# A change to a kernel

A Trainium2 kernel in raw Bass for eight cores. Each change is traced through the code before it is run; then its result is given, and at the end why.

## The inputs

From the reference program:

~~~python
D_MODEL = 1024
BATCH = 8
SEQ = 4096
DEPTH = 1
GRID_W = 64
CTX_LEN = 256
FOURIER_WIDTH = D_MODEL // 2
FOURIER_GROUPS = 4
FOURIER_GROUP_DIM = FOURIER_WIDTH // FOURIER_GROUPS
LRU_WIDTH = D_MODEL
LRU_HEADS = 8
LRU_HEAD_DIM = LRU_WIDTH // LRU_HEADS
LRU_CONV_W = 4
LRU_C = 8.0
N_DIR = 2
D_FF = 2816
N_MOD = 6
RMS_EPS = 1e-6
IN_WIDTH = FOURIER_WIDTH + 2 * LRU_WIDTH + 2 * D_MODEL
def setup_inputs(seed: int = 0) -> dict:
    key = jax.random.key(seed)
    ks = jax.random.split(key, 24)
    f32 = jnp.float32
    L, D, R, F = DEPTH, D_MODEL, LRU_WIDTH, FOURIER_WIDTH
    def nrm(k, shape, scale):
        return jax.random.normal(k, shape, f32) * scale
    a_target = jax.random.uniform(ks[12], (L, N_DIR, R), f32, 0.9, 0.999)
    sig = a_target ** (1.0 / LRU_C)
    lru_lambda = jnp.log(sig) - jnp.log1p(-sig)
    return {
        "x": nrm(ks[0], (BATCH, SEQ, D), 1.0),
        "c": nrm(ks[1], (BATCH, D), 1.0),
        "ctx": nrm(ks[2], (BATCH, CTX_LEN, D), 1.0),
        "c_ctx": nrm(ks[3], (D,), 1.0),
        "mod_w": nrm(ks[4], (L, D, N_MOD * D), 0.5 * D ** -0.5),
        "mod_b": nrm(ks[5], (L, N_MOD * D), 0.02),
        "norm1_g": 1.0 + nrm(ks[6], (L, D), 0.02),
        "norm2_g": 1.0 + nrm(ks[7], (L, D), 0.02),
        "w_in": nrm(ks[8], (L, D, IN_WIDTH), D ** -0.5),
        "lru_conv_w": nrm(ks[9], (L, LRU_CONV_W, R), LRU_CONV_W ** -0.5),
        "lru_conv_b": nrm(ks[10], (L, R), 0.02),
        "lru_ga_w": nrm(ks[11], (L, N_DIR, LRU_HEADS, LRU_HEAD_DIM, LRU_HEAD_DIM), LRU_HEAD_DIM ** -0.5),
        "lru_ga_b": nrm(ks[13], (L, N_DIR, R), 0.02),
        "lru_gx_w": nrm(ks[14], (L, N_DIR, LRU_HEADS, LRU_HEAD_DIM, LRU_HEAD_DIM), LRU_HEAD_DIM ** -0.5),
        "lru_gx_b": nrm(ks[15], (L, N_DIR, R), 0.02),
        "lru_lambda": lru_lambda,
        "w_fourier": nrm(ks[16], (L, F, D), F ** -0.5),
        "w_lru_out": nrm(ks[17], (L, R, D), R ** -0.5),
        "w_o": nrm(ks[18], (L, D, D), D ** -0.5),
        "ffn_w_up": nrm(ks[19], (L, D, 2 * D_FF), D ** -0.5),
        "ffn_conv_w": nrm(ks[20], (L, 3, 3, 2 * D_FF), 1.0 / 3.0),
        "ffn_conv_b": nrm(ks[21], (L, 2 * D_FF), 0.02),
        "ffn_w_down": nrm(ks[22], (L, D_FF, D), D_FF ** -0.5),
        "final_g": 1.0 + nrm(ks[23], (D,), 0.02),
    }
~~~

## The kernel

This version passes the check below. Parts that the changes do not touch are left out, as marked.

~~~python
import itertools
import numpy as np
import ml_dtypes
import concourse.bass as bass
import concourse.mybir as mybir
from concourse.bass_utils import run_bass_kernel_spmd
AF = mybir.ActivationFunctionType
ALU = mybir.AluOpType
F32 = mybir.dt.float32
BF16 = mybir.dt.bfloat16
SB_BASE = 16640
SB_END = 229344
NTOK = 4096
D = 1024
NCTX = 256
DFF = 2816
EPS = 1e-6
YSCALE = float(1.0 / np.sqrt(4096.0 * 128.0))
NB = 8
class Q:
    def __init__(self, e, passed):
        self.e = e
        self.passed = passed
    def wait_ge(self, sem, v):
        if v > 0 and self.passed.get(sem, 0) < v:
            self.passed[sem] = v
            self.e.wait_ge(SEM[sem], v)
SEM = {}
def build_program():
    nc = bass.Bass("TRN2", target_bir_lowering=False)
    def din(name, shape, dt=F32):
        return nc.dram_tensor(name, list(shape), dt, kind="ExternalInput").ap()
# ... lines 33 to 61 left out
    out_d = nc.dram_tensor("out", [NTOK, D], F32, kind="ExternalOutput").ap()
    win_s = nc.dram_tensor("win_s", [18, 128, 2048], BF16, kind="Internal").ap()
    wf_s = nc.dram_tensor("wf_s", [4, 128, 1024], BF16, kind="Internal").ap()
    wr_s = nc.dram_tensor("wr_s", [4, 128, 2048], BF16, kind="Internal").ap()
    wo_s = nc.dram_tensor("wo_s", [4, 128, 2048], BF16, kind="Internal").ap()
    wu_s = nc.dram_tensor("wu_s", [22, 128, 2048], BF16, kind="Internal").ap()
    wd_s = nc.dram_tensor("wd_s", [2, 128, 22, 512], BF16, kind="Internal").ap()
    x1_s = nc.dram_tensor("x1_s", [NTOK, D], F32, kind="Internal").ap()
    ps = [nc.alloc_psum_tensor(f"ps{i}", [128, 512], F32) for i in range(8)]
    class Alloc:
        def __init__(self, off):
            self.off = off
        def __call__(self, name, shape, dtype):
            n = 2 if dtype == BF16 else 4
            for d in shape[1:]:
                n *= d
            off, self.off = self.off, self.off + (n + 63) // 64 * 64
            assert self.off <= SB_END, (name, self.off)
            return nc.alloc_sbuf_tensor_at(name, list(shape), dtype, offset=off)
# ... lines 81 to 98 left out
    FBQ = sb("FBQ", [128, 44, 4], F32)
    I32 = sb("I32", [128, 32], BF16)
    small = sb("small", [128, 64], F32)
    SEL = sb("SEL", [2, 128], F32)
    EPS_AP = sb("EPS_AP", [128, 1], F32)
    QUARTER = sb("QUARTER", [128, 1], F32)
    G2ROW = sb("G2ROW", [128, D], F32)
    FGROW = sb("FGROW", [128, D], F32)
# ... lines 107 to 109 left out
    GA = sb("GA", [128, 2048], BF16)
    GX = sb("GX", [128, 2048], BF16)
    DYN = (sb.off + 63) // 64 * 64
    ZX_OFF = DYN
    Y_OFF = ZX_OFF + 65664
    ZF_OFF = Y_OFF + 32768
    T_OFF = ZF_OFF + 32768
    ZX = Alloc(ZX_OFF)("ZX", [128, 8, 4100], BF16)
    Y = Alloc(Y_OFF)("Y", [128, 4, 4096], BF16)
    ZF = Alloc(ZF_OFF)("ZF", [128, 32, 512], BF16)
# ... lines 120 to 134 left out
    for n in names:
        SEM[n] = nc.alloc_semaphore(name=n)
    passed = {k: {} for k in ("pe", "act", "dve", "pool", "sp")}
    def stage(pe=None, act=None, dve=None, pool=None, sp=None):
        with nc.Block() as block:
            if pe:
                @block.tensor
                def _(e):
                    pe(Q(e, passed["pe"]))
            if act:
                @block.scalar
                def _(e):
                    act(Q(e, passed["act"]))
            if dve:
                @block.vector
                def _(e):
                    dve(Q(e, passed["dve"]))
            if pool:
                @block.gpsimd
                def _(e):
                    pool(Q(e, passed["pool"]))
            if sp:
                @block.sync
                def _(e):
                    sp(Q(e, passed["sp"]))
    def act_norm_stats(q, i, xt, junk):
        e, sc = q.e, small[:, (2 * i) % 64:(2 * i) % 64 + 2]
        e.activation(out=junk[:], in_=xt, func=AF.Square, accum_out=sc[:, 0:1]).then_inc(SEM["n_sum"], 1)
        q.wait_ge("n_sum", i + 1)
        e.activation(out=sc[:, 1:2], in_=sc[:, 0:1], func=AF.Sqrt, bias=EPS_AP[:, 0:1], scale=1.0 / D).then_inc(SEM["n_rms"], 1)
    def dve_norm_scale(q, i, xt, xs):
        e, sc = q.e, small[:, (2 * i) % 64:(2 * i) % 64 + 2]
        q.wait_ge("n_rms", i + 1)
        e.reciprocal(out=sc[:, 1:2], in_=sc[:, 1:2]).then_inc(SEM["n_rcp"], 1)
        q.wait_ge("n_rcp", i + 1)
        q.wait_ge("n_tr", 2 * (i - 1))
        e.tensor_scalar(out=xs[i % 2][:], in0=xt, scalar1=sc[:, 1:2], scalar2=None, op0=ALU.mult).then_inc(SEM["n_xs"], 1)
    def pe_norm_transpose(q, i, xs, banks):
        e = q.e
        q.wait_ge("n_xs", i + 1)
        for half in range(2):
            q.wait_ge("n_eva" if half == 0 else "n_evd", i)
            for c in range(4):
                kc = half * 4 + c
                ins = e.transpose(ps[banks[half]][:, c * 128:(c + 1) * 128], xs[i % 2][:, kc * 128:(kc + 1) * 128], identf[:])
            ins.then_inc(SEM["n_tr"], 1)
    def act_norm_evict(q, i, scol, bcol, dst, bank):
        q.wait_ge("n_tr", 2 * i + 1)
        for kc in range(4):
            ins = q.e.activation(out=dst(kc), in_=ps[bank][:, kc * 128:(kc + 1) * 128], func=AF.Identity,
                                 bias=bcol[:, kc:kc + 1], scale=scol[:, kc:kc + 1])
        ins.then_inc(SEM["n_eva"], 1)
    def dve_norm_evict(q, i, scol, bcol, dst, bank):
        q.wait_ge("n_tr", 2 * i + 2)
        for kc in range(4, 8):
            ins = q.e.tensor_scalar(out=dst(kc), in0=ps[bank][:, (kc - 4) * 128:(kc - 3) * 128], scalar1=scol[:, kc:kc + 1],
                                    scalar2=bcol[:, kc:kc + 1], op0=ALU.mult, op1=ALU.add)
        ins.then_inc(SEM["n_evd"], 1)
    al = Alloc(ZX_OFF)
    MW = al("MW", [128, 8, 6144], BF16)
    MROW = Alloc(ZF_OFF)("MROW", [2, 6144], F32)
    al = Alloc(T_OFF)
    MBROW = al("MBROW", [2, 6144], F32)
    CV = al("CV", [128, 8, 2], F32)
    SCB = al("SCB", [128, 8, 2], BF16)
    FGT = al("FGT", [2, D], F32)
# ... lines 201 to 203 left out
    def sp_mod(q):
        e = q.e
        for dst, src in ((identf, idf_d), (identb, idb_d), (cc, cc_d), (n1g, n1g_d), (n2g, n2g_d), (lcw, lcw_d), (lcb, lcb_d),
                         (gab, gab_d), (gxb, gxb_d), (cneg, lam_d), (I32, i32_d), (FBQ, fbq_d)):
            e.dma_start(out=dst[:], in_=src).then_inc(SEM["consts"], 16)
        e.dma_start(out=CV[:], in_=cvec_d).then_inc(SEM["modin"], 16)
        e.dma_start(out=MBROW[:], in_=modb_d).then_inc(SEM["modin"], 16)
        q.wait_ge("sel", 3)
        e.dma_start(out=FGT[0:1, :], in_=fg_d).then_inc(SEM["fgt"], 16)
    def pool_mod(q):
        e = q.e
        for i in range(6):
            e.dma_start(out=MW[:, :, i * 1024:(i + 1) * 1024], in_=modw_v[:, :, i * 1024:(i + 1) * 1024]).then_inc(SEM[f"mw{i}"], 16)
        e.dma_start(out=GA[:], in_=ga_d).then_inc(SEM["gates"], 16)
        e.dma_start(out=GX[:], in_=gx_d).then_inc(SEM["gates"], 16)
        for m in range(18):
            e.dma_start(out=win_s[m].rearrange("p (kc c) -> p kc c", c=256), in_=win_v[m]).then_inc(SEM[f"cv_win{m // 4}"], 16)
    def act_mod(q):
        e = q.e
        q.wait_ge("modin", 32)
        e.activation(out=SCB[:], in_=CV[:], func=AF.Silu).then_inc(SEM["silu"], 1)
        for r, row in enumerate((G1ROW, G2ROW, FGROW)):
            for hc in range(2):
                q.wait_ge("rowmm", 2 * r + hc + 1)
                e.activation(out=row[:, hc * 512:(hc + 1) * 512], in_=ps[3 + hc][:], func=AF.Copy).then_inc(SEM["rowcp"], 1)
        q.wait_ge("consts", 192)
        e.activation(out=cneg[:], in_=cneg[:], func=AF.Exp, scale=-1.0).then_inc(SEM["lamt"], 1)
        q.wait_ge("lamt", 1)
        e.activation(out=cneg[:], in_=cneg[:], func=AF.Ln, bias=1.0).then_inc(SEM["lamt"], 1)
# ... lines 233 to 252 left out
    def dve_mod(q):
# ... lines 254 to 273 left out
        q.wait_ge("lamt", 2)
        e.tensor_scalar(out=cnegh[:], in0=cneg[:], scalar1=-4.0, scalar2=None, op0=ALU.mult).then_inc(SEM["lamt"], 1)
        q.wait_ge("lamt", 3)
        e.tensor_scalar(out=cneg[:], in0=cneg[:], scalar1=-8.0, scalar2=None, op0=ALU.mult)
# ... lines 278 to 280 left out
    XA = [Alloc(Y_OFF + i * 16384)(f"XA{i}", [128, 4, D], F32) for i in range(2)]
    al = Alloc(T_OFF)
    WA = al("WA", [128, 6, 8, 256], BF16)
    HL = [al(f"HL{i}", [128, 8, 512], BF16) for i in range(2)]
    JUNK = al("JUNK", [128, D], BF16)
    XS = [al(f"XS{i}", [128, D], F32) for i in range(2)]
    ZXC = Alloc(ZF_OFF)("ZXC", [128, 8, 260], BF16)
    al = Alloc(ZX_OFF)
# ... lines 289 to 294 left out
    def ctx_dst(j):
        return lambda kc: HL[0][:, kc, j * 128:(j + 1) * 128]
    def gate_slot(h):
        return h // 2, 4 + h // 2, slice((h % 2) * 256, (h % 2) * 256 + 256)
    def sp_ctx(q):
        e = q.e
        e.dma_start(out=XA[0][:, 0:2, :], in_=ctx_d.rearrange("(j p) d -> p j d", p=128)).then_inc(SEM["ctx"], 16)
        q.wait_ge("cv_win0", 64)
        q.wait_ge("cv_win1", 64)
        e.dma_start(out=WA[:].rearrange("p m kc c -> p m (kc c)"), in_=win_s[0:6].rearrange("m p f -> p m f")).then_inc(SEM["wa"], 16)
# ... lines 305 to 384 left out
    def pool_ctx(q):
        q.wait_ge("c_u", 32)
        q.e.tensor_copy(out=kUB[:], in_=kU[:]).then_inc(SEM["c_ub"], 1)
    stage(pe_ctx, act_ctx, dve_ctx, pool_ctx, sp_ctx)
    x_v = x_d.rearrange("(b j p) d -> b p j d", p=128, j=4)
    N_A = 2
    def a_dst(blk, j):
        return lambda kc: HL[blk % 2][:, kc, j * 128:(j + 1) * 128]
    def sp_a(q):
        for blk in range(NB):
            if blk >= 2:
                q.wait_ge("n_xs", N_A + 4 * (blk - 2) + 4)
            q.e.dma_start(out=XA[blk % 2][:], in_=x_v[blk]).then_inc(SEM[f"xa{blk % 2}"], 16)
    def pe_a_prep(q, blk, j):
        pe_norm_transpose(q, N_A + 4 * blk + j, XS, (0, 1))
# ... lines 400 to 482 left out
    def pool_a(q):
# ... lines 484 to 494 left out
        for hc in range(2):
            for m in range(11):
                e.dma_start(out=wd_s[hc][:, 2 * m:2 * m + 2, :], in_=wd_v[hc][:, 2 * m:2 * m + 2, :]).then_inc(SEM["cv_wd"], 16)
    stage(pe_a, act_a, dve_a, pool_a, sp_a)
    al = Alloc(T_OFF)
    CSB = [al(f"CSB{i}", [128, 16, 512], BF16) for i in range(3)]
    PQB = [al(f"PQB{i}", [128, 512], BF16) for i in range(2)]
    CS2 = al("CS2", [128, 32, 2], BF16)
    def sp_f(q):
        e = q.e
        e.dma_start(out=CS2[:], in_=cs2_d).then_inc(SEM["cst"], 16)
        for r in range(16):
            if r >= 3:
                q.wait_ge("f_mm", 4 * (r - 2))
            e.dma_start(out=CSB[r % 3][:], in_=cs_d[r // 2, r % 2]).then_inc(SEM[f"cs{r % 3}"], 16)
# ... lines 510 to 545 left out
        def mirror(ev):
            kb, g = ev // 4, ev % 4
            k0, s0 = kb * 256, 1 if kb == 0 else 0
            lo, hi = 4096 - k0 - 255, 4096 - k0 - s0
            q.wait_ge("f_cc", ev + 1)
            e.activation(out=Y[:, g, lo:hi + 1][:, ::-1], in_=ps[5 + 2 * (ev % 2)][:, s0:256], func=AF.Copy, scale=YSCALE).then_inc(SEM["f_ya"], 1)
# ... lines 552 to 565 left out
    def dve_f(q):
        e = q.e
        for ev in range(32):
            kb, g = ev // 4, ev % 4
            q.wait_ge("f_cc", ev + 1)
            e.tensor_scalar(out=Y[:, g, kb * 256:kb * 256 + 256], in0=ps[4 + 2 * (ev % 2)][:, 0:256], scalar1=YSCALE, scalar2=None, op0=ALU.mult).then_inc(SEM["f_yd"], 1)
        for g in range(4):
            ev = 32 + g
            q.wait_ge("f_cc", ev + 1)
            e.tensor_scalar(out=Y[:, g, 2048:2049], in0=ps[4 + 2 * (ev % 2)][:, 0:1], scalar1=YSCALE, scalar2=None, op0=ALU.mult).then_inc(SEM["f_yd"], 1)
    stage(pe_f, act_f, dve_f, None, sp_f)
    al = Alloc(ZF_OFF)
    LU = al("LU", [128, 4096], F32)
    LUB = al("LUB", [128, 4096], BF16)
    LH1 = al("LH1", [128, 4096], F32)
    LSET = [(al(f"LR{i}", [128, 1024], F32), al(f"LI{i}", [128, 1024], F32), al(f"LA{i}", [128, 1024], F32)) for i in range(3)]
    LHB = al("LHB", [128, 1024], F32)
    LCAR = al("LCAR", [128, 16], F32)
    LDG = al("LDG", [128, 2, 4, 128], BF16)
    TH, TW, NH = 1024, 512, 4
    def dirs(h):
        return (0, 1) if h % 2 == 0 else (1, 0)
    def quarters(d):
        return list(range(NH)) if d == 0 else list(range(NH - 1, -1, -1))
    def conv_order(h):
        return list(range(NH)) if h == 0 else quarters(dirs(h - 1)[1])
    def segs(h):
        return [(di, d, oi, hf) for di, d in enumerate(dirs(h)) for oi, hf in enumerate(quarters(d))]
    def conv_at(h, hf):
        return 4 * h + conv_order(h).index(hf)
    def pe_l_conv(q, h, pos):
        e, hf = q.e, conv_order(h)[pos]
        q.wait_ge("l_dg", h + 1)
        q.wait_ge("zxpad", 2)
        for s in range(2):
            ti = 2 * hf + s
            c = 8 * h + 2 * pos + s
            q.wait_ge("l_u", c - 3)
            for k in range(4):
                ins = e.matmul(ps[4 + c % 4][:], lhsT=LDG[:, h % 2, k, :], rhs=ZX[:, h, ti * TW + k:ti * TW + k + TW], start=k == 0, stop=k == 3)
            ins.then_inc(SEM["l_cmm"], 1)
    def act_l_conv(q, h, pos):
        e, hf = q.e, conv_order(h)[pos]
        if h > 0:
            q.wait_ge("l_bu", 8 * (h - 1) + 4 + pos + 1)
        for s in range(2):
            ti = 2 * hf + s
            c = 8 * h + 2 * pos + s
            q.wait_ge("l_cmm", c + 1)
            q.wait_ge("l_ub", 4 * (h - 1) + 4)
            e.activation(out=LU[:, ti * TW:(ti + 1) * TW], in_=ps[4 + c % 4][:], func=AF.Identity, bias=lcb[:, h:h + 1]).then_inc(SEM["l_u"], 1)
# ... lines 617 to 714 left out
        def diag(h):
            q.wait_ge("l_cmm", 8 * (h - 1))
            e.tensor_tensor(out=LDG[:, h % 2], in0=identb[:].unsqueeze(1).broadcast_to([128, 4, 128]),
                            in1=lcw[:, h, :].unsqueeze(2).broadcast_to([128, 4, 128]), op=ALU.mult).then_inc(SEM["l_dg"], 1)
        def cast(h, pos):
            hf = conv_order(h)[pos]
            q.wait_ge("l_u", 8 * h + 2 * pos + 2)
            if h > 0:
                q.wait_ge("l_gmm", 4 * (8 * (h - 1) + 4 + pos) + 4)
            e.tensor_copy(out=LUB[:, hf * TH:(hf + 1) * TH], in_=LU[:, hf * TH:(hf + 1) * TH]).then_inc(SEM["l_ub"], 1)
# ... lines 725 to 731 left out
    al = Alloc(ZF_OFF)
    XQ = [al(f"XQ{i}", [128, D], F32) for i in range(6)]
    HLB = [al(f"HLB{i}", [128, 8, 512], BF16) for i in range(2)]
    MG = al("MG", [128, 8, 512], BF16)
    GT = [al(f"GT{i}", [128, 512], F32) for i in range(2)]
    XSB = [al(f"XSB{i}", [128, D], F32) for i in range(2)]
    JUNKB = al("JUNKB", [128, D], BF16)
    NSB = min(8, (SB_END - al.off) // 4096)
    assert NSB >= 6, NSB
    RB = [al(f"rb{i}", [128, 2048], BF16) for i in range(NSB)]
    al = Alloc(ga_off)
    SG = [al(f"SG{i}", [128, 512], F32) for i in range(4)]
    N_B = N_A + 32
# ... lines 745 to 750 left out
    NPB = len(panels)
    b_src = {"win": win_s, "wf": wf_s, "wr": wr_s, "wo": wo_s}
    def xq_slot(kind, blk, j):
        order = j if (kind == "norm" and blk == 0) else (4 + 8 * (blk - 1) + j if kind == "norm" else 8 + 8 * blk + j)
        if kind == "res" and blk == 7:
            order = 4 + 8 * 7 + j
        return order
    def sp_b(q):
# ... lines 759 to 781 left out
        def store(blk, j):
            o = xq_slot("res", blk, j)
            q.wait_ge("b_x1", 8 * blk + 2 * j + 2)
            stores[o % 6] += 1
            for rp in range(2):
                for cp in range(2):
                    e.dma_start(out=x1_q[4 * blk + j, rp, cp], in_=XQ[o % 6][64 * rp + cp:64 * rp + 64:2, :]).then_inc(SEM[f"x1st{o % 6}"], 16)
        load(4)
        for blk in range(NB):
            for p in range(NPB):
# ... lines 792 to 806 left out
                n = 1024 if src == "wf" else 2048
                e.dma_start(out=RB[k % NSB][:, 0:n], in_=b_src[src][m]).then_inc(SEM[f"w{k % NSB}"], 16)
                if p == 11 and blk + 1 < NB:
                    load(4 + 8 * blk + 4)
# ... lines 811 to 819 left out
    def b_panel(q, blk, p):
        k = NPB * blk + p
        q.wait_ge(f"w{k % NSB}", 16 * (k // NSB + 1))
        return RB[k % NSB]
    def pe_b(q):
# ... lines 825 to 871 left out
    def b_dst(blk, j):
        return lambda kc: HLB[blk % 2][:, kc, j * 128:(j + 1) * 128]
    def act_b(q):
        e = q.e
        def stats(blk, j):
            o = xq_slot("norm", blk, j)
            q.wait_ge(f"xq{o % 6}", 16 * (o // 6 + 1))
            act_norm_stats(q, N_B + 4 * blk + j, XQ[o % 6][:], JUNKB)
        def finish(blk, j):
            act_norm_evict(q, N_B + 4 * blk + j, S1[:, 0, :], B1[:, 0, :], b_dst(blk, j), 0)
# ... lines 882 to 902 left out
    def dve_b(q):
        e = q.e
        def scale(blk, j):
            o = xq_slot("norm", blk, j)
            dve_norm_scale(q, N_B + 4 * blk + j, XQ[o % 6][:], XSB)
        def finish(blk, j):
            dve_norm_evict(q, N_B + 4 * blk + j, S1[:, 0, :], B1[:, 0, :], b_dst(blk, j), 1)
# ... lines 910 to 912 left out
        for blk in range(NB):
# ... lines 914 to 919 left out
            for m in range(8):
# ... lines 921 to 928 left out
                e.tensor_tensor(out=MG[:, m, :], in0=sa[:], in1=sr[:], op=ALU.add).then_inc(SEM["b_mg"], 1)
                if blk + 1 < NB:
                    if 2 <= m < 6:
                        scale(blk + 1, m - 2)
                    if 3 <= m < 7:
                        finish(blk + 1, m - 3)
            for j in range(4):
# ... lines 936 to 938 left out
                for hc in range(2):
# ... lines 940 to 945 left out
                    e.tensor_tensor(out=xr[:, hs], in0=xr[:, hs], in1=GT[hc][:], op=ALU.add).then_inc(SEM["b_x1"], 1)
    stage(pe_b, act_b, dve_b, None, sp_b)
    PL = 17 * 33
    RGP = 4
    al = Alloc(g_off)
    FCQ = al("FCQ", [128, 44, 64], BF16)
    H2 = al("H2", [128, 8, 2112], BF16)
    pb_off = al.off
    PB = al("PB", [128, 22, 2048], BF16)
    U = al("U", [128, 2, 4, PL], BF16)
    RG = [al(f"rgn{i}", [128, 2048], BF16) for i in range(RGP)]
    WUP = [t[:].rearrange("p (kc c) -> p kc c", c=256) for t in RG]
    WDP = [t[:].rearrange("p (kc c) -> p kc c", c=512) for t in RG]
    dn_off = al.off
    UT = [al(f"UT{i}", [128, 2, 4, PL], BF16) for i in range(2)]
    P = [al(f"P{i}", [128, 4, 512], BF16) for i in range(2)]
    GTG = [al(f"GTG{i}", [128, 512], F32) for i in range(2)]
    DG = [al(f"DG{i}", [128, 64, 32], BF16) for i in range(3)]
    dn_end = al.off
    al = Alloc(pb_off)
    XP = [al(f"XP{i}", [128, D], F32) for i in range(17)]
    JUNKP = al("JUNKP", [128, D], BF16)
    XSP = [al(f"XSP{i}", [128, D], F32) for i in range(2)]
    assert al.off <= dn_off - RGP * 4096
    al = Alloc(dn_off)
    XN = [al(f"XN{i}", [128, D], F32) for i in range(2)]
    XSN = [al(f"XSN{i}", [128, D], F32) for i in range(2)]
    XR = [al(f"XR{i}", [128, D], F32) for i in range(5)]
    JUNKN = al("JUNKN", [128, D], BF16)
    DT = [al(f"DT{i}", [128, 512], F32) for i in range(2)]
    SOUT = small
    NT = 17
    def x1_rows(half, n):
        if n < 16:
            q_, iq = n // 4, n % 4
            r0 = q_ * 1024 + (16 * half + 4 * iq) * 32
            return [(0, 128, r0)]
        rp, i = (0, 16) if half == 0 else (1, 15)
        return [(32 * cp, 32, (2 * rp + cp) * 1024 + i * 32) for cp in range(2)]
    def npart(n):
        return 128 if n < 16 else 64
    out_v = out_d.rearrange("(i rp j cp) d -> rp cp i j d", rp=2, j=32, cp=2)
    def h_buffers(half, n):
        if half == 0:
            return XP[n], XSP[n % 2], JUNKP
        return XN[n % 2], XSN[n % 2], JUNKN
    def h_loaded(q, half, n):
        if half == 0:
            q.wait_ge(f"xp{n // 4}", 64 if n < 16 else 32)
        else:
            q.wait_ge(f"xn{n % 2}", 16 * (n // 2) + 16 * len(x1_rows(half, n)))
    def h_stats(q, half, n):
        e, t, k = q.e, NT * half + n, npart(n)
        sc = small[0:k, (2 * t) % 32:(2 * t) % 32 + 2]
        x, _, junk = h_buffers(half, n)
        h_loaded(q, half, n)
        q.wait_ge("h_xs", t - 8)
        e.activation(out=junk[0:k, :], in_=x[0:k, :], func=AF.Square, accum_out=sc[:, 0:1]).then_inc(SEM["h_sum"], 1)
        q.wait_ge("h_sum", t + 1)
        e.activation(out=sc[:, 1:2], in_=sc[:, 0:1], func=AF.Sqrt, bias=EPS_AP[0:k, 0:1], scale=1.0 / D).then_inc(SEM["h_rms"], 1)
    def h_scale(q, half, n):
        e, t, k = q.e, NT * half + n, npart(n)
        sc = small[0:k, (2 * t) % 32:(2 * t) % 32 + 2]
        x, xs, _ = h_buffers(half, n)
        q.wait_ge("h_rms", t + 1)
        e.reciprocal(out=sc[:, 1:2], in_=sc[:, 1:2]).then_inc(SEM["h_rcp"], 1)
        q.wait_ge("h_rcp", t + 1)
        q.wait_ge("h_tr", 2 * (t - 1))
        e.tensor_scalar(out=xs[0:k, :], in0=x[0:k, :], scalar1=sc[:, 1:2], scalar2=None, op0=ALU.mult).then_inc(SEM["h_xs"], 1)
    def h_transpose(q, half, n, banks, after):
        e, t, k = q.e, NT * half + n, npart(n)
        xs = h_buffers(half, n)[1]
        q.wait_ge("h_xs", t + 1)
        for hv in range(2):
            q.wait_ge("h_eva" if hv == 0 else "h_evd", after + 1)
            for c in range(4):
                kc = hv * 4 + c
                ins = e.transpose(ps[banks[hv]][:, c * 128:c * 128 + k], xs[0:k, kc * 128:(kc + 1) * 128], identf[0:k, 0:k])
            ins.then_inc(SEM["h_tr"], 1)
    def h_evict_act(q, half, n, bank):
        t, k = NT * half + n, npart(n)
        q.wait_ge("h_tr", 2 * t + 1)
        for kc in range(4):
            ins = q.e.activation(out=H2[:, kc, n * 128:n * 128 + k], in_=ps[bank][:, kc * 128:kc * 128 + k], func=AF.Identity,
                                 bias=B2[:, kc:kc + 1], scale=S2[:, kc:kc + 1])
        ins.then_inc(SEM["h_eva"], 1)
    def h_evict_dve(q, half, n, bank):
        t, k = NT * half + n, npart(n)
        q.wait_ge("h_tr", 2 * t + 2)
        for kc in range(4, 8):
            ins = q.e.tensor_scalar(out=H2[:, kc, n * 128:n * 128 + k], in0=ps[bank][:, (kc - 4) * 128:(kc - 4) * 128 + k], scalar1=S2[:, kc:kc + 1],
                                    scalar2=B2[:, kc:kc + 1], op0=ALU.mult, op1=ALU.add)
        ins.then_inc(SEM["h_evd"], 1)
    def first_banks(n):
        return (4, 5) if n % 2 == 0 else (6, 7)
    def down_banks(u):
        return [4 * (u % 2) + j for j in range(4)]
    def norm_tiles(u):
        return [2 * u, 2 * u + 1] + ([16] if u == 7 else [])
    def u_use(s, k):
        return 9 * s + k
    def u_done(q, use):
        if use >= 0:
            if use % 2 == 0:
                q.wait_ge("u_act", use // 2 + 1)
            else:
                q.wait_ge("u_dve", (use + 1) // 2)
    def u_evict(q, s, k, copy):
        half = s // 22
        use = u_use(s, k)
        bank = ps[use % 4]
        q.wait_ge("u_mm", use + 1)
        q.wait_ge("u_dma", 256 * s)
        q.wait_ge("u_pad", 1 if half == 0 else 2)
# ... lines 1060 to 1070 left out
    def sp_g(q):
        e = q.e
        for n in range(NT):
            for p0, k, r0 in x1_rows(0, n):
                e.dma_start(out=XP[n][p0:p0 + k, :], in_=x1_s[r0:r0 + k, :]).then_inc(SEM[f"xp{n // 4}"], 16)
        ring = []
        def panel(src, freed):
            k = len(ring)
            if k >= RGP:
                q.wait_ge(*ring[k - RGP])
            ring.append(freed)
            return k
        def up_panel(half, cp, wi):
            m = wi * 11 + cp
            s = 22 * half + 2 * cp + 1
            k = panel(None, ("u_mm", u_use(s, 8) + 1))
            if half == 0:
                q.wait_ge("cv_wu", 352)
            e.dma_start(out=RG[k % RGP][:], in_=wu_s[m]).then_inc(SEM[f"w{k % RGP}"], 16)
        def down_panel(half, u, g):
            nc_ = min(4, 22 - 4 * g)
            k = panel(None, ("d_mm", 22 * (8 * half + u) + 4 * g + nc_))
            q.wait_ge("cv_wd", 352)
            e.dma_start(out=WDP[k % RGP][:, 0:nc_, :], in_=wd_s[u % 2][:, 4 * g:4 * g + nc_, :]).then_inc(SEM[f"w{k % RGP}"], 16)
        def turn_u(s):
            for k in range(9):
                u_done(q, u_use(s, k))
            q.wait_ge("v_mm", 8 * (s - 1))
            if s == 22:
                down_over(q)
            for g in range(4):
                for p in range(4):
                    e.dma_start(out=UT[s % 2][32 * p:32 * p + 32, :, g, :], in_=U[32 * g:32 * g + 32, :, p, :]).then_inc(SEM["u_dma"], 16)
        def turn_p(s):
            c = s % 22
            q.wait_ge("v_p", 4 * s + 4)
            if s == 0:
                q.wait_ge("h_eva", NT)
                q.wait_ge("h_evd", NT)
            if c == 0:
                q.wait_ge("d_mm", 176 * (s // 22))
            for g in range(4):
                for p in range(4):
                    e.dma_start(out=PB[32 * g:32 * g + 32, c, 512 * p:512 * p + 512], in_=P[s % 2][32 * p:32 * p + 32, g, :]).then_inc(SEM[f"p_dma{s % 2}"], 16)
        for half in range(2):
            for wi in range(2):
                up_panel(half, 0, wi)
            for c in range(22):
                s = 22 * half + c
                if c % 2 == 1 and c < 21:
                    for wi in range(2):
                        up_panel(half, c // 2 + 1, wi)
# ... lines 1123 to 1125 left out
            for g in range(4):
                down_panel(half, 0, g)
            turn_p(22 * half + 21)
            for u in range(8):
                for g in range(4 if u == 0 else 0, 6):
                    down_panel(half, u, g)
    w_used = [(NPB * NB - i + NSB - 1) // NSB for i in range(RGP)]
    def ring_wait(q, k):
        q.wait_ge(f"w{k % RGP}", 16 * (w_used[k % RGP] + k // RGP + 1))
    def up_ring(half, cp, wi):
        return (22 + 48) * half + 2 * cp + wi
    def down_ring(half, u, g):
        return (22 + 48) * half + 22 + 6 * u + g
    def pe_g(q):
        e = q.e
        def up(s):
            half, c = s // 22, s % 22
            for k in range(9):
                use = u_use(s, k)
                if use >= 4:
                    u_done(q, use - 4)
                if half == 1 and use < u_use(22, 4):
                    q.wait_ge("d_og", 4 * 7)
                if c == 0:
                    n = 2 * NT if half == 1 else (4 * (k % 4) + 4 if k < 8 else NT)
                    q.wait_ge("h_eva", n)
                    q.wait_ge("h_evd", n)
                for wi in ((k // 4,) if k < 8 else (0, 1)):
                    r = up_ring(half, c // 2, wi)
                    ring_wait(q, r)
                    w = WUP[r % RGP]
                    for kc in range(8):
                        if k < 8:
# ... lines 1159 to 1161 left out
                        ins = e.matmul(o, lhsT=w[:, kc, (c % 2) * 128:(c % 2) * 128 + 128], rhs=rhs, start=kc == 0, stop=kc == 7)
                ins.then_inc(SEM["u_mm"], 1)
        def conv(s):
            half = s // 22
            q.wait_ge("u_dma", 256 * (s + 1))
            if s == 22:
                q.wait_ge("d_og", 4 * 8)
            for g in range(4):
                for wi in range(2):
                    q.wait_ge("v_dg", 2 * s + wi + 1)
                    n = 4 * s + g - 2
                    q.wait_ge("v_gelu" if wi == 0 else "v_p", n + 1)
                    ut = UT[s % 2][:, wi, g, :].rearrange("p (i j) -> p i j", j=33)
                    for nb in range(4):
# ... lines 1176 to 1178 left out
                                       lhsT=DG[(2 * s + wi) % 3][:, m0:m0 + 4, :].rearrange("p o c -> p (o c)"),
                                       rhs=ut[:, a:a + 16, b:b + 32], start=nb == 0, stop=nb == 3)
                    ins.then_inc(SEM["v_mm"], 1)
        def down(half, u):
            tg = u // 2
            todo = norm_tiles(u) if half == 0 else []
            marks = {11 + 4 * i: n for i, n in enumerate(todo)}
            q.wait_ge("d_og", 4 * (8 * half + u - 1))
            if half == 0 and u > 0:
                q.wait_ge("h_eva", NT + norm_tiles(u - 1)[-1] + 1)
                q.wait_ge("h_evd", NT + norm_tiles(u - 1)[-1] + 1)
            if u == 0:
                for k in range(9):
                    u_done(q, u_use(22 * half + 21, k))
                q.wait_ge("p_dma0", 256 * 11 * (half + 1))
            for c in range(22):
                if u == 0 and c == 21:
                    q.wait_ge("p_dma1", 256 * 11 * (half + 1))
                elif u == 0 and c == 1:
                    q.wait_ge("p_dma1", 256 * (11 * (half + 1) - 1))
                r = down_ring(half, u, c // 4)
                ring_wait(q, r)
                for j in range(4):
                    t = 4 * tg + j
                    ins = e.matmul(ps[down_banks(u)[j]][:], lhsT=PB[:, c, t * 128:(t + 1) * 128], rhs=WDP[r % RGP][:, c % 4, :], start=c == 0, stop=c == 21)
                ins.then_inc(SEM["d_mm"], 1)
                if c in marks:
                    n = marks[c]
                    if u == 0:
                        q.wait_ge("v_gelu", 88)
                        q.wait_ge("v_p", 88)
                    else:
                        q.wait_ge("d_og", 4 * u)
                    h_transpose(q, 1, n, down_banks(u + 1)[0:2], NT + n - 1)
        for n in range(NT):
            h_transpose(q, 0, n, first_banks(n), n - 2)
        for half in range(2):
            for c in range(22):
                up(22 * half + c)
# ... lines 1218 to 1222 left out
    def out_tile(half, j):
        return 16 * half + j
    def down_over(q):
        q.wait_ge("o_out", 16)
        for i in range(5):
            q.wait_ge(f"os{i}", 64 * len([t for t in range(16) if t % 5 == i]))
    def act_g(q):
        e = q.e
        def copy(dst, src):
            return e.activation(out=dst, in_=src, func=AF.Copy)
        def ends(half, u):
            for j in range(4):
                t = out_tile(half, 4 * (u // 2) + j)
                sc = SOUT[:, 32 + (2 * t) % 32:32 + (2 * t) % 32 + 2]
                q.wait_ge("d_x1", 4 * (8 * half + u) + j + 1)
                q.wait_ge("o_out", t - 8)
                e.activation(out=JUNKN[:], in_=XR[t % 5][:], func=AF.Square, accum_out=sc[:, 0:1]).then_inc(SEM["o_sum"], 1)
                q.wait_ge("o_sum", t + 1)
                e.activation(out=sc[:, 1:2], in_=sc[:, 0:1], func=AF.Sqrt, bias=EPS_AP[:, 0:1], scale=1.0 / D).then_inc(SEM["o_rms"], 1)
        for n in range(NT):
            h_stats(q, 0, n)
            if n > 0:
                h_evict_act(q, 0, n - 1, first_banks(n - 1)[0])
        h_evict_act(q, 0, NT - 1, first_banks(NT - 1)[0])
        for half in range(2):
            for c in range(23):
                s = 22 * half + c
                if c < 22:
                    for k in range(9):
                        if u_use(s, k) % 2 == 0:
                            u_evict(q, s, k, copy).then_inc(SEM["u_act"], 1)
                if c > 0:
                    s -= 1
                    for g in range(4):
                        n = 4 * s + g
                        q.wait_ge("v_mm", 2 * n + 1)
                        q.wait_ge("v_p", n - 1)
                        if s == 22:
                            down_over(q)
                        e.activation(out=GTG[n % 2][:], in_=ps[4 + 2 * (g % 2)][:], func=AF.Gelu_apprx_tanh, bias=FBQ[:, s % 22, g:g + 1]).then_inc(SEM["v_gelu"], 1)
            if half == 0:
                q.wait_ge("v_mm", 8 * 22)
                for u in range(8):
                    for n in norm_tiles(u):
                        h_stats(q, 1, n)
                    for n in norm_tiles(u):
                        h_evict_act(q, 1, n, down_banks(u + 1)[0])
                    if u >= 2 and u % 2 == 0:
                        ends(half, u - 1)
                ends(half, 7)
            else:
                for u in range(1, 8, 2):
                    ends(half, u)
    def dve_g(q):
        e = q.e
        def copy(dst, src):
            return e.tensor_copy(out=dst, in_=src)
        def residual(half, u):
            hc = u % 2
            hs = slice(hc * 512, (hc + 1) * 512)
            for j in range(4):
                o = 4 * (8 * half + u) + j
                t = out_tile(half, 4 * (u // 2) + j)
                q.wait_ge("d_mm", 22 * (8 * half + u) + 22)
                q.wait_ge("d_x1", o - 1)
                e.tensor_tensor(out=DT[o % 2][:], in0=ps[down_banks(u)[j]][:], in1=G2ROW[:, hs], op=ALU.mult).then_inc(SEM["d_og"], 1)
                q.wait_ge("d_og", o + 1)
                q.wait_ge(f"xr{t % 5}", 16 * (t // 5 + 1))
                e.tensor_tensor(out=XR[t % 5][:, hs], in0=XR[t % 5][:, hs], in1=DT[o % 2][:], op=ALU.add).then_inc(SEM["d_x1"], 1)
        def ends(half, u):
            for j in range(4):
                t = out_tile(half, 4 * (u // 2) + j)
                rc = SOUT[:, 32 + (2 * t) % 32 + 1:32 + (2 * t) % 32 + 2]
                q.wait_ge("o_rms", t + 1)
                e.reciprocal(out=rc, in_=rc).then_inc(SEM["o_rcp"], 1)
                q.wait_ge("o_rcp", t + 1)
                e.scalar_tensor_tensor(out=XR[t % 5][:], in0=XR[t % 5][:], scalar=rc, in1=FGROW[:], op0=ALU.mult, op1=ALU.mult).then_inc(SEM["o_out"], 1)
        for n in range(NT):
            h_scale(q, 0, n)
            if n > 0:
                h_evict_dve(q, 0, n - 1, first_banks(n - 1)[1])
        h_evict_dve(q, 0, NT - 1, first_banks(NT - 1)[1])
        for half in range(2):
            for c in range(23):
                s = 22 * half + c
                if c < 22:
                    for k in range(9):
                        if u_use(s, k) % 2 == 1:
                            u_evict(q, s, k, copy).then_inc(SEM["u_dve"], 1)
                if c > 0:
                    s -= 1
                    for g in range(4):
                        n = 4 * s + g
                        q.wait_ge("v_mm", 2 * n + 2)
                        q.wait_ge("v_gelu", n + 1)
                        if s == 22:
                            down_over(q)
                        if s >= 2:
                            q.wait_ge(f"p_dma{s % 2}", 256 * (s // 2))
                        e.scalar_tensor_tensor(out=P[s % 2][:, g, :], in0=ps[5 + 2 * (g % 2)][:], scalar=FBQ[:, 22 + s % 22, g:g + 1], in1=GTG[n % 2][:],
                                               op0=ALU.add, op1=ALU.mult).then_inc(SEM["v_p"], 1)
            for u in range(8):
                if u > 0:
                    residual(half, u - 1)
                if half == 0:
                    for n in norm_tiles(u):
                        h_scale(q, 1, n)
                        h_evict_dve(q, 1, n, down_banks(u + 1)[1])
                if u >= 2 and u % 2 == 0:
                    ends(half, u - 1)
            residual(half, 7)
            ends(half, 7)
    def pool_g(q):
# ... lines 1336 to 1338 left out
        q.wait_ge("taps", 16)
        def diag(s, wi):
            d = 2 * s + wi
            q.wait_ge("v_mm", 8 * ((d - 3) // 2) + (7 if d % 2 == 1 else 8))
            e.tensor_tensor(out=DG[d % 3][:], in0=I32[:].unsqueeze(1).broadcast_to([128, 64, 32]),
                            in1=FCQ[:, 2 * (s % 22) + wi, :].unsqueeze(2).broadcast_to([128, 64, 32]), op=ALU.mult).then_inc(SEM["v_dg"], 1)
        def next_norm(n):
            if n >= 2:
                q.wait_ge("h_xs", NT + n - 1)
                q.wait_ge("h_sum", NT + n - 1)
            for p0, k, r0 in x1_rows(1, n):
                e.dma_start(out=XN[n % 2][p0:p0 + k, :], in_=x1_s[r0:r0 + k, :]).then_inc(SEM[f"xn{n % 2}"], 16)
        def residual_in(half, j):
            t = out_tile(half, j)
            if t >= 5:
                q.wait_ge(f"os{t % 5}", 64 * (t // 5))
            p0, k, r0 = x1_rows(half, j)[0]
            e.dma_start(out=XR[t % 5][:], in_=x1_s[r0:r0 + 128, :]).then_inc(SEM[f"xr{t % 5}"], 16)
        def result(half, j):
            t = out_tile(half, j)
            ch, iq = j // 4, j % 4
            q.wait_ge("o_out", t + 1)
            for i in range(4):
                e.dma_start(out=out_v[ch // 2, ch % 2, 16 * half + 4 * iq + i], in_=XR[t % 5][32 * i:32 * i + 32, :]).then_inc(SEM[f"os{t % 5}"], 16)
        for half in range(2):
# ... lines 1364 to 1370 left out
                    q.wait_ge("u_dma", 256 * 22)
                    e.memset(U[:, :, 2:4, 33 * 16:33 * 17], 0.0).then_inc(SEM["u_pad"], 1)
            q.wait_ge("v_mm", 8 * 22 * (half + 1))
            q.wait_ge("v_p", 4 * 22 * (half + 1))
            for sl in range(2):
                q.wait_ge(f"p_dma{sl}", 256 * 11 * (half + 1))
            if half == 0:
                next_norm(0)
                next_norm(1)
            for j in range(5):
                residual_in(half, j)
            for u in range(8):
                if half == 0 and u > 0:
                    for n in norm_tiles(u):
                        next_norm(n)
                if u >= 2 and u % 2 == 0:
                    for j in range(4):
                        result(half, 4 * (u // 2 - 1) + j)
                    for j in range(4):
                        if 4 * (u // 2) + 1 + j < 16:
                            residual_in(half, 4 * (u // 2) + 1 + j)
# ... lines 1392 to 1397 left out
_CONSTS = {}
def _consts():
# ... lines 1400 to 1403 left out
    k = np.arange(2048, dtype=np.int64)
    ang = 2.0 * np.pi * ((n[:, None] * k[None, :]) % 4096).astype(np.float64) / 4096.0
    C = np.cos(ang).astype(np.float32)
    S = np.sin(ang).astype(np.float32)
# ... lines 1408 to 1413 left out
    c = np.arange(128, dtype=np.int64)
    a2 = 2.0 * np.pi * ((c[:, None] * c[None, :]) % 128).astype(np.float64) / 128.0
    _CONSTS["cc"] = np.concatenate([np.cos(a2), -np.sin(a2), np.sin(a2)], axis=1).astype(np.float32).astype(bf)
    _CONSTS["identf"] = np.eye(128, dtype=np.float32)
    _CONSTS["identb"] = np.eye(128, dtype=np.float32).astype(bf)
    _CONSTS["i32"] = np.tile(np.eye(32, dtype=np.float32), (4, 1)).astype(bf)
    return _CONSTS
def _patch_taps(w):
    w = w.reshape(3, 3, 2, 22, 4, 32)
    t = np.zeros((2, 2, 32, 22, 2, 4, 2, 2, 2, 2), np.float32)
    for pr, pc, a, b, ro, co in itertools.product(range(2), repeat=6):
        dr, dc = 2 * a - 1 + pr - ro, 2 * b - 1 + pc - co
        if abs(dr) <= 1 and abs(dc) <= 1:
            t[pr, pc, :, :, :, :, a, b, ro, co] = w[dr + 1, dc + 1].transpose(3, 1, 0, 2)
    return np.ascontiguousarray(t.reshape(128, 44, 64))
def make_in_maps(x, c, ctx, c_ctx, mod_w, mod_b, norm1_g, norm2_g, w_in, lru_conv_w, lru_conv_b,
# ... lines 1430 to 1432 left out
    K = _consts()
    col8 = lambda v: f(np.asarray(v).reshape(8, 128).T)
    p28 = lambda v: f(np.asarray(v).reshape(2, 8, 128).transpose(2, 0, 1))
    shared = {
        "mod_w": f(mod_w[0]),
        "mod_b2": f(np.tile(np.asarray(mod_b[0]).reshape(1, -1), (2, 1))),
# ... lines 1439 to 1449 left out
        "fbq": f(np.tile(np.asarray(ffn_conv_b[0]).reshape(44, 4, 32).transpose(2, 0, 1), (4, 1, 1))),
# ... lines 1451 to 1466 left out
_NC = {}
def kernel(**inputs):
    if "nc" not in _NC:
        _NC["nc"] = build_program()
    in_maps = make_in_maps(**inputs)
    res = run_bass_kernel_spmd(_NC["nc"], in_maps, core_ids=list(range(8)))
    out = np.stack([np.asarray(r["out"]) for r in res.results], axis=0)
    return out.astype(np.float32)
~~~

## The check

Each version is built for the chip and then run in the instruction-level simulator with its race detector on. The run must end, and the outputs must be finite and agree with the reference within bounds. A version can fail by a data race, a semaphore race, a deadlock, NaN or inf, wrong values, a read of memory that it has not written, or a refusal by the build. The simulator fills memory that was never written with NaN and refuses most reads of bytes that still belong to an earlier tile. The race detector takes semaphore waits and drains, with what follows from them, as order. Queue order serves between TensorE's matmuls and transposes, except in the row-tile case below; on another engine it does not order a compute instruction's write after an earlier compute instruction's read, whatever the distance. It also counts as data races, when nothing orders them, two engines on one PSUM bank and 32-partition quadrant, reads included; two matmuls from different row tiles of one tiling mode into one bank and quadrant; and two Pool instructions in which different Q7 cores both read or both write the same 16 partitions, the cores being counted from each operand's start partition. A wait on an engine's compute instruction covers its earlier compute instructions. Most reads of SBUF or PSUM bytes last written under another tensor's name are refused, padding included.

## Change 1, to the kernel above

~~~diff
--- before.py
+++ after.py
@@ -949,6 +949,7 @@
     RGP = 4
     al = Alloc(g_off)
     FCQ = al("FCQ", [128, 44, 64], BF16)
+    H2_OFF = al.off
     H2 = al("H2", [128, 8, 2112], BF16)
     pb_off = al.off
     PB = al("PB", [128, 22, 2048], BF16)
@@ -956,6 +957,8 @@
     RG = [al(f"rgn{i}", [128, 2048], BF16) for i in range(RGP)]
     WUP = [t[:].rearrange("p (kc c) -> p kc c", c=256) for t in RG]
     WDP = [t[:].rearrange("p (kc c) -> p kc c", c=512) for t in RG]
+    al2 = Alloc(H2_OFF)
+    WDH = [al2(f"wdh{i}", [128, 4, 512], BF16) for i in range(4)]
     dn_off = al.off
     UT = [al(f"UT{i}", [128, 2, 4, PL], BF16) for i in range(2)]
     P = [al(f"P{i}", [128, 4, 512], BF16) for i in range(2)]
@@ -1041,7 +1044,9 @@
     def down_banks(u):
         return [4 * (u % 2) + j for j in range(4)]
     def norm_tiles(u):
-        return [2 * u, 2 * u + 1] + ([16] if u == 7 else [])
+        if u == 0:
+            return []
+        return list(range(3 * u - 3, 3 * u)) if u < 4 else [2 * u + 1, 2 * u + 2]
     def u_use(s, k):
         return 9 * s + k
     def u_done(q, use):
@@ -1089,9 +1094,21 @@
             e.dma_start(out=RG[k % RGP][:], in_=wu_s[m]).then_inc(SEM[f"w{k % RGP}"], 16)
         def down_panel(half, u, g):
             nc_ = min(4, 22 - 4 * g)
-            k = panel(None, ("d_mm", 22 * (8 * half + u) + 4 * g + nc_))
-            q.wait_ge("cv_wd", 352)
-            e.dma_start(out=WDP[k % RGP][:, 0:nc_, :], in_=wd_s[u % 2][:, 4 * g:4 * g + nc_, :]).then_inc(SEM[f"w{k % RGP}"], 16)
+            if half == 0:
+                k = panel(None, ("d_mm", 22 * u + 4 * g + nc_))
+                q.wait_ge("cv_wd", 352)
+                e.dma_start(out=WDP[k % RGP][:, 0:nc_, :], in_=wd_s[u % 2][:, 4 * g:4 * g + nc_, :]).then_inc(SEM[f"w{k % RGP}"], 16)
+                return
+            i = 6 * u + g
+            if i < 4:
+                q.wait_ge(*ring[up_ring(1, 10, 0) - 2 + i])
+            elif i < 8:
+                q.wait_ge("u_mm", u_use(43, 8) + 1)
+            else:
+                pu, pg = (i - 8) // 6, (i - 8) % 6
+                q.wait_ge("d_mm", 22 * (8 + pu) + 4 * pg + min(4, 22 - 4 * pg))
+            buf, sem, _ = last_panel(i)
+            e.dma_start(out=buf[:, 0:nc_, :], in_=wd_s[u % 2][:, 4 * g:4 * g + nc_, :]).then_inc(SEM[sem], 16)
         def turn_u(s):
             for k in range(9):
                 u_done(q, u_use(s, k))
@@ -1129,7 +1146,12 @@
             for u in range(8):
                 for g in range(4 if u == 0 else 0, 6):
                     down_panel(half, u, g)
-    w_used = [(NPB * NB - i + NSB - 1) // NSB for i in range(RGP)]
+    w_used = [(NPB * NB - i + NSB - 1) // NSB for i in range(8)]
+    def last_panel(i):
+        k = up_ring(1, 11, 0) + i % 8
+        if i % 8 < 4:
+            return WDP[k % RGP], f"w{k % RGP}", 16 * (w_used[k % RGP] + k // RGP + 1 + i // 8)
+        return WDH[i % 8 - 4], f"w{i % 8}", 16 * (w_used[i % 8] + i // 8 + 1)
     def ring_wait(q, k):
         q.wait_ge(f"w{k % RGP}", 16 * (w_used[k % RGP] + k // RGP + 1))
     def up_ring(half, cp, wi):
@@ -1182,9 +1204,9 @@
         def down(half, u):
             tg = u // 2
             todo = norm_tiles(u) if half == 0 else []
-            marks = {11 + 4 * i: n for i, n in enumerate(todo)}
+            marks = {7 + 6 * i: n for i, n in enumerate(todo)}
             q.wait_ge("d_og", 4 * (8 * half + u - 1))
-            if half == 0 and u > 0:
+            if half == 0 and u > 1:
                 q.wait_ge("h_eva", NT + norm_tiles(u - 1)[-1] + 1)
                 q.wait_ge("h_evd", NT + norm_tiles(u - 1)[-1] + 1)
             if u == 0:
@@ -1196,19 +1218,20 @@
                     q.wait_ge("p_dma1", 256 * 11 * (half + 1))
                 elif u == 0 and c == 1:
                     q.wait_ge("p_dma1", 256 * (11 * (half + 1) - 1))
-                r = down_ring(half, u, c // 4)
-                ring_wait(q, r)
+                if half == 0:
+                    r = down_ring(half, u, c // 4)
+                    ring_wait(q, r)
+                    wd = WDP[r % RGP]
+                else:
+                    wd, sem, full = last_panel(6 * u + c // 4)
+                    q.wait_ge(sem, full)
                 for j in range(4):
                     t = 4 * tg + j
-                    ins = e.matmul(ps[down_banks(u)[j]][:], lhsT=PB[:, c, t * 128:(t + 1) * 128], rhs=WDP[r % RGP][:, c % 4, :], start=c == 0, stop=c == 21)
+                    ins = e.matmul(ps[down_banks(u)[j]][:], lhsT=PB[:, c, t * 128:(t + 1) * 128], rhs=wd[:, c % 4, :], start=c == 0, stop=c == 21)
                 ins.then_inc(SEM["d_mm"], 1)
                 if c in marks:
                     n = marks[c]
-                    if u == 0:
-                        q.wait_ge("v_gelu", 88)
-                        q.wait_ge("v_p", 88)
-                    else:
-                        q.wait_ge("d_og", 4 * u)
+                    q.wait_ge("d_og", 4 * u)
                     h_transpose(q, 1, n, down_banks(u + 1)[0:2], NT + n - 1)
         for n in range(NT):
             h_transpose(q, 0, n, first_banks(n), n - 2)
@@ -1239,6 +1262,9 @@
                 e.activation(out=JUNKN[:], in_=XR[t % 5][:], func=AF.Square, accum_out=sc[:, 0:1]).then_inc(SEM["o_sum"], 1)
                 q.wait_ge("o_sum", t + 1)
                 e.activation(out=sc[:, 1:2], in_=sc[:, 0:1], func=AF.Sqrt, bias=EPS_AP[:, 0:1], scale=1.0 / D).then_inc(SEM["o_rms"], 1)
+        def next_norm(n):
+            for p0, k, r0 in x1_rows(1, n):
+                e.dma_start(out=XN[n % 2][p0:p0 + k, :], in_=x1_s[r0:r0 + k, :]).then_inc(SEM[f"xn{n % 2}"], 16)
         for n in range(NT):
             h_stats(q, 0, n)
             if n > 0:
@@ -1262,11 +1288,15 @@
                         e.activation(out=GTG[n % 2][:], in_=ps[4 + 2 * (g % 2)][:], func=AF.Gelu_apprx_tanh, bias=FBQ[:, s % 22, g:g + 1]).then_inc(SEM["v_gelu"], 1)
             if half == 0:
                 q.wait_ge("v_mm", 8 * 22)
+                next_norm(0)
+                next_norm(1)
                 for u in range(8):
                     for n in norm_tiles(u):
                         h_stats(q, 1, n)
-                    for n in norm_tiles(u):
                         h_evict_act(q, 1, n, down_banks(u + 1)[0])
+                        if n + 2 < NT:
+                            q.wait_ge("h_xs", NT + n + 1)
+                            next_norm(n + 2)
                     if u >= 2 and u % 2 == 0:
                         ends(half, u - 1)
                 ends(half, 7)
@@ -1342,12 +1372,6 @@
             q.wait_ge("v_mm", 8 * ((d - 3) // 2) + (7 if d % 2 == 1 else 8))
             e.tensor_tensor(out=DG[d % 3][:], in0=I32[:].unsqueeze(1).broadcast_to([128, 64, 32]),
                             in1=FCQ[:, 2 * (s % 22) + wi, :].unsqueeze(2).broadcast_to([128, 64, 32]), op=ALU.mult).then_inc(SEM["v_dg"], 1)
-        def next_norm(n):
-            if n >= 2:
-                q.wait_ge("h_xs", NT + n - 1)
-                q.wait_ge("h_sum", NT + n - 1)
-            for p0, k, r0 in x1_rows(1, n):
-                e.dma_start(out=XN[n % 2][p0:p0 + k, :], in_=x1_s[r0:r0 + k, :]).then_inc(SEM[f"xn{n % 2}"], 16)
         def residual_in(half, j):
             t = out_tile(half, j)
             if t >= 5:
@@ -1374,15 +1398,9 @@
             q.wait_ge("v_p", 4 * 22 * (half + 1))
             for sl in range(2):
                 q.wait_ge(f"p_dma{sl}", 256 * 11 * (half + 1))
-            if half == 0:
-                next_norm(0)
-                next_norm(1)
             for j in range(5):
                 residual_in(half, j)
             for u in range(8):
-                if half == 0 and u > 0:
-                    for n in norm_tiles(u):
-                        next_norm(n)
                 if u >= 2 and u % 2 == 0:
                     for j in range(4):
                         result(half, 4 * (u // 2 - 1) + j)
~~~

### Trace

1. The diff, hunk by hunk.
 - `H2_OFF` records the start of `H2`.
 - `WDH`: four `[128, 4, 512]` BF16 tiles laid over `H2`.
 - `norm_tiles`: a new split of the 17 tiles over u = 1..7.
 - `down_panel`: half 1 uses eight buffers (`WDP`, `WDH`) and semaphores `w0`..`w7`.
 - `w_used` grows from `RGP` to 8 entries; `last_panel` is new.
 - PE `down`: marks at c = 7, 13, 19; half 1 takes `wd, sem, full`; the `v_gelu`/`v_p` waits go.
 - `next_norm` moves from the Pool queue to the ACT queue; ACT now does statistics and eviction tile by tile.

2. `WDH` space and lifetime. `H2` takes 8*2112*2 = 33792 bytes and the four tiles take 16384, so they lie inside it. The last readers of `H2` are the `up(43)` matmuls. Panels i = 4..7 wait `q.wait_ge("u_mm", u_use(43, 8) + 1)`, the final matmul group. Each panel is DMA-written under its `WDH` name before PE reads it. For g = 5 only two chunks are written, and c = 20, 21 read indices 0 and 1. No stale read arises here.

3. New tile split. u = 1: 0,1,2; u = 2: 3,4,5; u = 3: 6,7,8; u = 4: 9,10; u = 5: 11,12; u = 6: 13,14; u = 7: 15,16. That is all 17 once, in order, which `h_eva`/`h_evd` counts need. The exclusion `u > 1` avoids indexing the empty list of u = 0.

4. Could PE overwrite conv banks 4..7 at u = 1 before ACT and DVE read them, now that the explicit waits are gone? In `down(0, 0)` PE passes `q.wait_ge("p_dma1", 256 * 11 * (half + 1))` at c = 21. The DMA of s = 21 follows `turn_p`'s `v_p` wait of 88, and each `v_p` follows its `v_gelu`. PE therefore has the order before u = 1, and the suspicion closes.

5. Transposes within a mark use `down_banks(u + 1)[0:2]`, the banks of u-1. `q.wait_ge("d_og", 4 * u)` covers residual u-1. Successive tiles on the one bank pair wait `h_eva`/`h_evd` up to NT+n. At u = 2: tile 3 waits 20 evictions, tile 5 waits 22; `down(0, 3)` waits 23. Consistent. The final tile, 16, gives 34, which `up(22)` requires.

6. `XN` loads from ACT. The first two follow ACT's `v_mm` 176, so every conv read of `UT[0]`, under `XN[0]` and `XN[1]`, is over; `UT`'s writes precede those reads through `u_dma`. For n+2, ACT has waited its own `h_sum` in `h_stats` and then `q.wait_ge("h_xs", NT + n + 1)`, which covers the DVE read. Semaphore counts: `xn0` for n = 2 expects 32; for n = 16 expects 16*8+32 = 160, all of its nine uses. A DMA issued from ACT is HWDGE, as the Trainium skill's DMA page allows. Ordering holds.

7. Cross-engine cycle at half 0: ACT at u = 1 does statistics 0, DVE does `residual(0, 0)` then `h_scale`, PE transposes at c = 7, then ACT and DVE evict. `residual` needs `d_mm` 22 and `xr` loads by Pool, neither depending on u = 1. At u = 2 the chain repeats with `d_og` 8, and `ends` comes after the evictions on both ACT and DVE. No cycle in the printed lines.

8. Half 1 `WDP` indices. `up_ring(1, 10, 0)` = 70+20 = 90, so i = 0..3 wait `ring[88]`..`ring[91]`, the last holders of the four slots. In `last_panel`, k = 92 + i%8, slot (92+i)%4 = i for i < 4, and k//4+1 = 24, one above panel 88's 23. For i = 8: 25, the next. Correct. For i >= 8 the slot is freed by the `d_mm` of panel i-8: i = 8 gives pu = 0, pg = 0, `d_mm` 22*8+4 = 180. Correct.

9. `WDH` semaphores: value `16 * (w_used[i % 8] + i // 8 + 1)` on `w4`..`w7`. Does `w_used` count what stage b put there? Stage b increments `f"w{k % NSB}"`. The formula `(NPB * NB - i + NSB - 1) // NSB` counts uses only for i < NSB; for i >= NSB it still yields a large positive number. So NSB must be 8 for entry 7.

10. NSB = `min(8, (SB_END - al.off) // 4096)`. From `ZF_OFF`: XQ 24576, HLB 16384, MG 8192, GT 4096, XSB 8192, JUNKB 2048, sum 63488. `ZF_OFF` = DYN + 65664 + 32768 = DYN + 98432. Remaining = 229344 - 161920 - DYN = 67424 - DYN. NSB = 8 needs DYN <= 34656.
 Printed allocations below DYN: FBQ 704, I32 64, small 256, SEL 512, EPS_AP 64, QUARTER 64, G2ROW 4096, FGROW 4096, GA 4096, GX 4096 = 18048. With base 16640, DYN >= 34688. The remainder is at most 32736, short of 32768, so NSB <= 7 on printed lines alone.
 The allocation lines left out must also hold `identf`, `identb`, `cc`, the norm and gate columns and `G1ROW`, which stay live. Adding 512+256+768 and 4096 gives 40320 before small columns, leaving at most 27104, so NSB = 6, the least that the assertion allows.

11. Effect with NSB = 6. Stage b never increments `w6` or `w7`. `w_used[6]` is (8*NPB - 1)//6; the code tests `p == 11`, so NPB is at least 12 and the entry at least 15. Panel i = 6 (half 1, u = 1, g = 0) is written once with `SEM["w6"]` +16. PE at c = 0 of `down(1, 1)` waits for 16*(15+1) = 256 or more. Later `w6` panels are i = 14, 22, 30, 38, 46, giving at most 96 in all. Also i = 14 waits for `d_mm` of panel 6, which PE never issues. With NSB = 7, `w7` would fail alike.

12. Semaphore names are in lines left out. They are made before NSB is computed, and the cap `min(8, ...)` fits a fixed list of eight; if `w6` were absent the build would stop with a missing key. That stays the lesser possibility.

13. Weighing: the overlay, the ACT loads, the bank handover and the ring arithmetic all close. The count in `w_used` for entries at or beyond NSB is certain on every schedule: PE is expected to stop at `q.wait_ge(sem, full)` on `w6` in half 1, u = 1, with SP stuck behind `d_mm`. No race was found ahead of that point. The forecast is a hang.

Verdict before the run: it deadlocks (chance of passing: 4 in 100).

### Result

The version deadlocked.

~~~text
DeadlockException: Deadlock detected!
simulate(): machine quiescent with 5 timeline(s) still parked — deadlock:
  Core 0: SP waits for PE, PE waits for SP.
  Core 0: SP is stuck at I-27355 (EventSemaphore, just before kernel.py:1111): d_mm (Sem248) is 198 and must be >= 202. PE I-20931 (Matmult, kernel.py:1230) would add 1, but comes 4 instructions after I-20927, where PE is stuck; 153 more instructions would add to it.
  Core 0: PE is stuck at I-20927 (EventSemaphore, just before kernel.py:1230): w6 (Sem195) is 16 and must be >= 512. SP I-27356 (DMACopy, kernel.py:1111) would add 16, but comes 1 instruction after I-27355, where SP is stuck; 4 more instructions would add to it. What has yet to be added would bring it only to 96.
  Core 0: DVE is stuck at I-24649 (EventSemaphore, just before kernel.py:1318): d_mm (Sem248) is 198 and must be >= 220. PE I-20931 (Matmult, kernel.py:1230) would add 1, but comes 4 instructions after I-20927, where PE is stuck; 153 more instructions would add to it.
  Core 0: PL is stuck at I-25146 (EventSemaphore, just before kernel.py:1386): o_out (Sem254) is 16 and must be >= 17. DVE I-24669 (TensorScalarPtr, kernel.py:1329) would add 1, but comes 20 instructions after I-24649, where DVE is stuck; 15 more instructions would add to it.
  Core 0: ACT is stuck at I-22996 (EventSemaphore, just before kernel.py:1262): d_x1 (Sem250) is 36 and must be >= 37. DVE I-24653 (TensorTensor, kernel.py:1321) would add 1, but comes 4 instructions after I-24649, where DVE is stuck; 27 more instructions would add to it.
~~~

## Trying a fix

Step 11 found this fault. Its `w6` wait is PE's, the second stuck line: 512 = 16 * (31 + 1), against one +16 received and at most 96. SP's `d_mm` 202 follows. `w_used` must hold 0 for `i >= NSB`, which also corrects `w7`.

~~~diff
--- before.py
+++ after.py
@@ -1147,5 +1147,5 @@
                 for g in range(4 if u == 0 else 0, 6):
                     down_panel(half, u, g)
-    w_used = [(NPB * NB - i + NSB - 1) // NSB for i in range(8)]
+    w_used = [(NPB * NB - i + NSB - 1) // NSB if i < NSB else 0 for i in range(8)]
     def last_panel(i):
         k = up_ring(1, 11, 0) + i % 8
~~~

PE now waits for 16 on `w6` and `w7` at their first panels and for 96 at the last, exactly what SP adds. `w0` to `w5` keep their counts. Buffer reuse stays behind `d_mm`, and no space changes. The remaining risk is a fault in half 1 after u = 1, which the deadlock hid; the printed handovers of banks and buffers there are consistent, so a pass is likely. Chance of passing: 91 in 100.

The patched version passed the check.

The pass confirms that `w6` and `w7` can be met and that the rest of half 1, which the deadlock had hidden, closes too; the patched version was not run on a chip. The patch cures the fault: it changes two expected counts and gives up no overlap and no part of the change. `last_panel` could equally leave `w_used` out of its `WDH` return for indices at or above NSB.

## Why change 1 failed

A wait for an absolute count has to cover the increments that it stands for, and it must not ask for more than can ever arrive. Modulo use by `SEM[f"w{k % NSB}"]` reaches only the indices below NSB, and the ceiling formula holds for those alone. Before the change the table stopped at `RGP` = 4, and `assert NSB >= 6, NSB` kept that inside the range. A chip would hang too: the Trainium skill's hang page names unsatisfiable semaphore waits as a cause.

The trace in hindsight. The forecast was right. Step 9 decided it: the formula for i >= NSB "still yields a large positive number". Steps 10 and 11 made that a stop on `w6` in half 1, u = 1, and the message confirms it.

Step 11's 256 was a floor, from NPB of at least 12; the run's 512 gives NPB = 24 with NSB = 6. Step 10 rested partly on left-out allocations, and that value bears it out. Step 12's doubt closes: `w6` exists. Step 2 took the `H2` reads from `up`, whose operand lines are left out; the patched version's pass found no conflict there.

To carry over. When a change extends a table of earlier semaphore uses past the ring size that made it, evaluate the formula for each added index against the increments the earlier stage really issues, and compare the resulting wait with the total that can ever arrive.
